# A change to a kernel

A Trainium2 kernel in Tile. Each change is traced through the code before it is run; then its result is given, and at the end why.

## The inputs

From the reference program:

~~~python
D_MODEL = 1024
BATCH = 1
SEQ = 2048
DEPTH = 2
CHUNK = 64
MIX_WIDTH = D_MODEL
ATT_HEADS = 8
ATT_HEAD_DIM = 64
ATT_WIDTH = ATT_HEADS * ATT_HEAD_DIM
LEFT_CHUNKS = 8
BAND = (LEFT_CHUNKS + 1) * CHUNK
REL_CLIP = 256
RET_HEADS = 4
RET_HEAD_DIM = 128
RET_WIDTH = RET_HEADS * RET_HEAD_DIM
SPLIT_WIDTHS = (ATT_WIDTH, ATT_WIDTH, ATT_WIDTH, ATT_WIDTH,
                RET_WIDTH, RET_WIDTH, RET_WIDTH, RET_WIDTH)
IN_WIDTH = sum(SPLIT_WIDTHS)
EPS = 1e-6
ROPE_BASE = 10000.0
NEG_INF = -1e30
kernel_name = "hybrid_chunked_attn_retention"
_drawn_inputs = setup_inputs
def setup_inputs(seed: int = 0) -> dict:
    key = jax.random.key(seed)
    kx, kg, ki, ko, kb, kf = jax.random.split(key, 6)
    x = jax.random.normal(kx, (BATCH, SEQ, D_MODEL), jnp.float32)
    positions = jnp.arange(SEQ, dtype=jnp.int32)
    norm_gain = 1.0 + 0.02 * jax.random.normal(kg, (DEPTH, D_MODEL), jnp.float32)
    w_in = jax.random.normal(ki, (DEPTH, D_MODEL, IN_WIDTH), jnp.float32) * D_MODEL ** -0.5
    w_out = jax.random.normal(ko, (DEPTH, MIX_WIDTH, D_MODEL), jnp.float32) * MIX_WIDTH ** -0.5
    rel_bias = 0.1 * jax.random.normal(kb, (DEPTH, ATT_HEADS, 2 * REL_CLIP + 1), jnp.float32)
    final_gain = 1.0 + 0.02 * jax.random.normal(kf, (D_MODEL,), jnp.float32)
    return {"x": x, "positions": positions, "norm_gain": norm_gain, "w_in": w_in,
            "w_out": w_out, "rel_bias": rel_bias, "final_gain": final_gain}
def setup_inputs(seed=0):
    import zlib
    import numpy as np
    out = dict(_drawn_inputs(seed))
    spreads = {}
    factors = {'rel_bias': 8.0, 'final_gain': 2.703}
    for name, (base, spread) in spreads.items():
        noise = np.random.default_rng([zlib.crc32(name.encode()), seed]).standard_normal(out[name].shape)
        drawn = base * np.exp(spread * noise) if base else spread * noise
        out[name] = __import__('jax').numpy.asarray(drawn.astype(out[name].dtype))
    for name, factor in factors.items():
        out[name] = (out[name] * factor).astype(out[name].dtype)
    return out
~~~

## The kernel

This version passes the check below.

~~~python
from contextlib import ExitStack
import concourse.bass as bass
import concourse.tile as tile
from concourse import mybir
from concourse.masks import make_identity
from concourse._compat import with_exitstack
F16 = mybir.dt.float16
BF16 = mybir.dt.bfloat16
F32 = mybir.dt.float32
I32 = mybir.dt.int32
AF = mybir.ActivationFunctionType
ALU = mybir.AluOpType
AX = mybir.AxisListType
PSUM = bass.MemoryType.PSUM
DRAM = bass.MemoryType.DRAM
P = 128
EPS = 1e-6
SQRT_HALF_PI = 1.5707963267948966
RELW = 767
NEG = -1e20
@with_exitstack
def hybrid_trunk(ctx: ExitStack, tc: tile.TileContext, x, pos, gain, w_in, w_out, rel, fgain,
                 invf, dmask, dcol, out):
    nc = tc.nc
    SEQ, D = x.shape
    DEPTH = w_in.shape[0]
    KT = D // P
    NT = SEQ // P
    NS = SEQ // 512
    NSW = 4
    act, dve, pool, pe, sp = nc.scalar, nc.vector, nc.gpsimd, nc.tensor, nc.sync
    E = mybir.EngineType
    cp = ctx.enter_context(tc.tile_pool(name="cp", bufs=1))
    b1 = ctx.enter_context(tc.tile_pool(name="b1", bufs=1))
    b2 = ctx.enter_context(tc.tile_pool(name="b2", bufs=2))
    b3 = ctx.enter_context(tc.tile_pool(name="b3", bufs=3))
    hp = ctx.enter_context(tc.tile_pool(name="hp", bufs=NS))
    w4 = ctx.enter_context(tc.tile_pool(name="w4", bufs=5))
    gp = ctx.enter_context(tc.tile_pool(name="gp", bufs=5))
    dp = ctx.enter_context(tc.tile_pool(name="dp", bufs=1, space=DRAM))
    psD = ctx.enter_context(tc.tile_pool(name="psD", bufs=2, space=PSUM))
    psS = ctx.enter_context(tc.tile_pool(name="psS", bufs=1, space=PSUM))
    psR = ctx.enter_context(tc.tile_pool(name="psR", bufs=2, space=PSUM))
    ctx.enter_context(tc.manual_schedule(engines={E.PE, E.DVE, E.Activation, E.Pool}))
    warm = cp.tile([P, 1], F32, tag="warm", name="warm")
    pool.memset(warm, 0.0)
    act.activation(warm, warm, AF.Exp)
    ones = cp.tile([P, P], BF16, tag="ones", name="ones")
    pool.memset(ones, 1.0)
    ident = cp.tile([P, P], F32, tag="ident", name="ident")
    make_identity(nc, ident)
    mhalf = cp.tile([P, 1], F32, tag="mhalf", name="mhalf")
    pool.memset(mhalf, -0.5)
    gsb = cp.tile([P, DEPTH * KT], F32, tag="gsb", name="gsb")
    invf_sb = cp.tile([P, 1], F32, tag="invf", name="invf_sb")
    msk = cp.tile([P, 4, P], F32, tag="msk", name="msk")
    dcs = cp.tile([P, 12], F32, tag="dcs", name="dcs")
    y_d = [dp.tile([P, D], F32, tag=f"y_d{t}", name=f"y_d{t}") for t in range(NT)]
    x_d = [dp.tile([P, D], F32, tag=f"x_d{t}", name=f"x_d{t}") for t in range(NT)]
    tab_d = [dp.tile([2, P, 512], F32, tag=f"tab{n}", name=f"tab{n}") for n in range(NS)]
    TWO_PI = 6.283185307179586
    P1 = TWO_PI * 4096.0
    PA, PB, PC, PD = 25600.0, 134.0, 1.921875, 84.0 / 16384.0
    PE_ = P1 - PA - PB - PC - PD
    QA = 6.28125
    QB = round((TWO_PI - QA) * 2.0 ** 21) / 2.0 ** 21
    QC = TWO_PI - QA - QB
    MAGIC = 12582912.0
    PI_CL = 3.14159250259399414
    def tables(n):
        T = n
        pi = b1.tile([P, 256], I32, tag="raw", name=f"pi{n}")
        for hf in range(2):
            o = n * 512 + hf * 256
            sp.dma_start(pi[hf * 64:(hf + 1) * 64, :], pos[None, o:o + 256].to_broadcast([64, 256]))
        wk = w4.tile([P, 4, 256], F32, tag="w4", name=f"rtw{T}")
        ang, k, r, k2 = (wk[:, i, :] for i in range(4))
        dve.tensor_copy(ang, pi)
        dve.tensor_scalar(ang, ang, invf_sb[:, 0:1], None, op0=ALU.mult)
        def rnd(dst, src, mul):
            dve.tensor_scalar(dst, src, mul, MAGIC, op0=ALU.mult, op1=ALU.add)
            dve.tensor_scalar(dst, dst, -MAGIC, None, op0=ALU.add)
        def sub(dst, kk, c):
            dve.scalar_tensor_tensor(out=dst, in0=kk, scalar=-c, in1=dst, op0=ALU.mult, op1=ALU.add)
        rnd(k, ang, 1.0 / P1)
        for c in (PA, PB, PC):
            sub(ang, k, c)
        yield
        dve.scalar_tensor_tensor(out=r, in0=k, scalar=-(PD + PE_), in1=ang, op0=ALU.mult, op1=ALU.add)
        rnd(k2, r, 1.0 / TWO_PI)
        sub(ang, k2, QA)
        sub(ang, k, PD)
        sub(ang, k2, QB)
        sub(ang, k, PE_)
        sub(ang, k2, QC)
        yield
        dve.tensor_scalar(ang, ang, PI_CL, -PI_CL, op0=ALU.min, op1=ALU.max)
        dve.tensor_scalar(k, ang, SQRT_HALF_PI, -TWO_PI, op0=ALU.is_gt, op1=ALU.mult)
        dve.scalar_tensor_tensor(out=k, in0=ang, scalar=SQRT_HALF_PI, in1=k, op0=ALU.add, op1=ALU.add)
        dve.tensor_scalar(k, k, PI_CL, -PI_CL, op0=ALU.min, op1=ALU.max)
        act.activation(r, ang, AF.Sin)
        act.activation(k2, k, AF.Sin)
        dve.tensor_scalar(ang, r, -1.0, None, op0=ALU.mult)
        yield
        for hf in range(2):
            sl = slice(hf * 64, hf * 64 + 64)
            cs = slice(hf * 256, hf * 256 + 256)
            sp.dma_start(tab_d[n][0, 0:64, cs], k2[sl, :])
            sp.dma_start(tab_d[n][0, 64:128, cs], k2[sl, :])
            sp.dma_start(tab_d[n][1, 0:64, cs], ang[sl, :])
            sp.dma_start(tab_d[n][1, 64:128, cs], r[sl, :])
        tab_done[0] = True
        yield
    def pow2_scale(mx, lo, nm):
        e = b2.tile([P, 1], I32, tag="p2e", name=f"e{nm}")
        s = b2.tile([P, 1], I32, tag="p2s", name=f"s{nm}", bufs=8)
        i = b2.tile([P, 1], I32, tag="p2i", name=f"i{nm}", bufs=24)
        if lo is not None:
            dve.tensor_scalar(mx, mx, lo, None, op0=ALU.max)
        dve.tensor_scalar(e, mx.bitcast(I32), 0x7F800000, None, op0=ALU.bitwise_and)
        dve.tensor_scalar(i, e, float(14 << 23), None, op0=ALU.subtract)
        dve.tensor_scalar(s, e, -1.0, float(268 << 23), op0=ALU.mult, op1=ALU.add)
        return s.bitcast(F32), i.bitcast(F32)
    def mul_cols(tag, a, b, c, nm, bufs=4):
        t_ = b2.tile([P, 1], F32, tag=tag, name=f"{tag}{nm}", bufs=bufs)
        if b is None:
            pool.tensor_scalar(t_, a, c, None, op0=ALU.mult)
        else:
            pool.tensor_scalar(t_, a, c, None, op0=ALU.mult)
            pool.tensor_tensor(t_, t_, b, op=ALU.mult)
        return t_
    hT = {}
    def rms(xt, scale, nm, junk, on_dve=False):
        ss = b2.tile([P, 1], F32, tag="ss", name=f"ss{nm}")
        if on_dve:
            dve.tensor_tensor_reduce(out=junk, in0=xt, in1=xt, scale=1.0, scalar=0.0, op0=ALU.mult, op1=ALU.add,
                                     accum_out=ss)
        else:
            act.activation(junk, xt, AF.Square, accum_out=ss)
        dve.tensor_scalar(ss, ss, 1.0 / (D * scale * scale), EPS / (scale * scale), op0=ALU.mult, op1=ALU.add)
        rs = b2.tile([P, 1], F32, tag="rs", name=f"rs{nm}")
        pool.tensor_tensor(rs, ss, mhalf, op=ALU.pow)
        return rs
    def norm(l, t, xt, xr, psum, on_dve=False):
        n, a = divmod(t, 4)
        if a == 0:
            hT[l, n] = (hp.tile([P, KT, 512], F16, tag="hTh", name=f"hTh{l}_{n}"),
                        hp.tile([P, KT, 512], F16, tag="hTl", name=f"hTl{l}_{n}"))
        hh, hl = hT[l, n]
        nm = f"n{l}_{t}"
        if xr is None:
            rs = rms(xt, 1024.0, nm, psS.tile([P, D], F32, tag=psum, name=f"pj{nm}"), on_dve)
            xr = xt
        else:
            rs = rms(xt, 1024.0, nm, xr, on_dve)
        yield
        act.activation(xr, xt, AF.Copy, scale=rs[:, 0:1])
        yield
        pt = psS.tile([P, KT, P], F32, tag=psum, name=f"pt{nm}")
        transpose_split(xr, hh[:, :, a * P:(a + 1) * P], hl[:, :, a * P:(a + 1) * P], pt)
        yield
    def transpose_split(src, dh, dl, pt):
        for kt in range(KT):
            pe.transpose(pt[:, kt, :], src[:, kt * P:(kt + 1) * P], ident)
        act.activation(dh, pt, AF.Copy)
        dve.tensor_tensor(dl, pt, dh, op=ALU.subtract)
    TSEC = (0, 1, 4, 5)
    VSEC = (2, 6, 3, 7)
    def load_sec(src, nm, halves=False):
        v = src.rearrange("(k p) c -> p k c", p=P)
        if not halves:
            st = w4.tile([P, KT, P], F32, tag="w4", name=f"st{nm}")
            sp.dma_start(st, v)
            return [(st, 0, KT)]
        h = KT // 2
        st = [b2.tile([P, h, P], F32, tag=("rot2", "rot3")[i], name=f"st{nm}_{i}") for i in range(2)]
        for i in range(2):
            sp.dma_start(st[i], v[:, i * h:(i + 1) * h, :])
        return [(st[i], i * h, (i + 1) * h) for i in range(2)]
    def gained(sts, l, on_dve=False):
        eng = dve if on_dve else pool
        for (st, k0, k1) in sts:
            eng.tensor_tensor(st, st, gsb[:, l * KT + k0:l * KT + k1, None].to_broadcast([P, k1 - k0, P]), op=ALU.mult)
    def absmax(sts, nm):
        m1 = b2.tile([P, len(sts)], F32, tag="m1", name=f"m1{nm}", bufs=4)
        for i, (st, k0, k1) in enumerate(sts):
            dve.tensor_reduce(m1[:, i:i + 1], st.rearrange("p k c -> p (k c)"), axis=AX.X, op=ALU.max,
                              apply_absolute_value=True)
        if len(sts) == 2:
            dve.tensor_tensor(m1[:, 0:1], m1[:, 0:1], m1[:, 1:2], op=ALU.max)
        return m1[:, 0:1]
    def lowp(m1, nm):
        mb = b2.tile([P, 1], BF16, tag="mb", name=f"mb{nm}", bufs=4)
        dve.tensor_copy(mb, m1)
        return mb
    def allsum(mb, nm):
        ps = psR.tile([P, 512], F32, tag="small", name=f"ms{nm}")
        pe.matmul(ps[:, 0:1], ones, mb, start=True, stop=True)
        m2 = b2.tile([P, 1], F32, tag="m2", name=f"m2{nm}")
        dve.tensor_scalar(m2, ps[:, 0:1], 2.0 ** -20, None, op0=ALU.max)
        return m2
    def convert(sts, dh, dl, s_):
        for (st, k0, k1) in sts:
            act.activation(dh[:, k0:k1, :], st, AF.Copy, scale=s_[:, 0:1])
        yield
        for (st, k0, k1) in sts:
            dve.scalar_tensor_tensor(out=dl[:, k0:k1, :], in0=st, scalar=s_[:, 0:1], in1=dh[:, k0:k1, :],
                                     op0=ALU.mult, op1=ALU.subtract)
        yield
    class Grp:
        tdone = 0
        vdone = 0
    def prep_T(l, s, g, halves=False):
        nm = f"T{l}_{s}"
        g.h = b3.tile([P, 4, KT, P], F16, tag="wh", name=f"wh{nm}")
        g.l = b3.tile([P, 4, KT, P], F16, tag="wl", name=f"wl{nm}")
        sv, iv = [None] * 4, [None] * 4
        c0 = s * P
        sts = [load_sec(w_in[l, :, TSEC[0] * 512 + c0:TSEC[0] * 512 + c0 + P], f"{nm}0", halves)]
        yield
        for j in range(4):
            if j < 3:
                o = TSEC[j + 1] * 512 + c0
                sts.append(load_sec(w_in[l, :, o:o + P], f"{nm}{j + 1}", halves))
            gained(sts[j], l, (l, s, j) == (0, 0, 0))
            yield
            yield
            m1 = lowp(absmax(sts[j], f"{nm}{j}"), f"{nm}{j}")
            yield
            yield
            m = allsum(m1, f"{nm}{j}")
            sv[j], iv[j] = pow2_scale(m, None, f"{nm}{j}")
            yield from convert(sts[j], g.h[:, j], g.l[:, j], sv[j])
            g.tdone = j + 1
            if j == 1:
                g.negc = mul_cols("negc", iv[0], iv[1], -(2.0 ** 9), nm)
                g.cinv = mul_cols("cinv", sv[0], sv[1], 2.0 ** -9, nm)
            if j == 2:
                g.urq = mul_cols("urq", iv[2], None, 2.0 ** -10, nm)
            if j == 3:
                g.urk = mul_cols("urk", iv[3], None, 2.0 ** -10, nm)
    def prep_V(l, s, g):
        nm = f"V{l}_{s}"
        g.vh = b3.tile([P, KT, 512], F16, tag="wh", name=f"wh{nm}")
        g.vl = b3.tile([P, KT, 512], F16, tag="wl", name=f"wl{nm}")
        c0 = s * P
        sts = []
        def ld(j):
            o = VSEC[j] * 512 + c0
            sts.append(load_sec(w_in[l, :, o:o + P], f"{nm}{j}"))
        def cv(j, s_):
            return convert(sts[j], g.vh[:, :, j * P:(j + 1) * P], g.vl[:, :, j * P:(j + 1) * P], s_)
        ld(0)
        ld(1)
        yield
        iv = [None] * 3
        for j in range(2):
            gained(sts[j], l)
            yield
            yield
            m1 = lowp(absmax(sts[j], f"{nm}{j}"), f"{nm}{j}")
            yield
            yield
            m = allsum(m1, f"{nm}{j}")
            sv, iv[j] = pow2_scale(m, None, f"{nm}{j}")
            yield from cv(j, sv)
            ld(2 + j)
        gained(sts[2], l)
        yield
        yield
        m2 = absmax(sts[2], f"{nm}2")
        gained(sts[3], l)
        yield
        yield
        m3 = absmax(sts[3], f"{nm}3")
        dve.tensor_tensor(m2, m2, m3, op=ALU.max)
        m2 = lowp(m2, f"{nm}2")
        yield
        yield
        m = allsum(m2, f"{nm}2")
        sv, iv[2] = pow2_scale(m, None, f"{nm}2")
        g.urv = mul_cols("urv", iv[1], None, 2.0 ** -10, nm)
        g.ugh = mul_cols("ugh", iv[2], None, 2.0 ** -11, nm)
        g.ka = mul_cols("ka", iv[0], iv[2], 2.0 ** -19, nm)
        gk = mul_cols("gqk", iv[2], dcs[:, 4 + s:5 + s], 2.0 ** -11, nm)
        dve.tensor_tensor(gk, gk, gk, op=ALU.mult)
        dve.reciprocal(gk, gk)
        g.ra = mul_cols("ra", gk, dcs[:, 8 + s:9 + s], 1.0, nm)
        g.re = mul_cols("re", gk, None, EPS, nm)
        yield from cv(2, sv)
        yield from cv(3, sv)
        g.vdone = 4
    def prep_Omax(l, go):
        nm = f"O{l}"
        mm = b2.tile([P, 1], F32, tag="omax", name=f"omax{nm}")
        st = load_sec(w_out[l, :, 0:P], f"{nm}m0")
        for j in range(KT):
            yield
            m1 = absmax(st, f"{nm}m{j}")
            if j + 1 < KT:
                st = load_sec(w_out[l, :, (j + 1) * P:(j + 2) * P], f"{nm}m{j + 1}")
            if j == 0:
                dve.tensor_copy(mm, m1)
            else:
                dve.tensor_tensor(mm, mm, m1, op=ALU.max)
        mm = lowp(mm, nm)
        yield
        yield
        m = allsum(mm, nm)
        sv, iv = pow2_scale(m, None, nm)
        go.os = b2.tile([P, 1], F32, tag="o_s", name=f"o_s{l}")
        go.oi = b2.tile([P, 1], F32, tag="o_i", name=f"o_i{l}")
        dve.tensor_copy(go.os, sv)
        dve.tensor_copy(go.oi, iv)
        yield
    def prep_O(l, c, g, go):
        nm = f"O{l}_{c}"
        g.vh = b3.tile([P, KT, 512], F16, tag="wh", name=f"wh{nm}")
        g.vl = b3.tile([P, KT, 512], F16, tag="wl", name=f"wl{nm}")
        sts = [load_sec(w_out[l, :, c * 512:c * 512 + P], f"{nm}0")]
        yield
        for j in range(4):
            if j < 3:
                o = c * 512 + (j + 1) * P
                sts.append(load_sec(w_out[l, :, o:o + P], f"{nm}{j + 1}"))
            yield from convert(sts[j], g.vh[:, :, j * P:(j + 1) * P], g.vl[:, :, j * P:(j + 1) * P], go.os)
    toep = {}
    def bias_scratch(l, s):
        for hh in range(2):
            h = 2 * s + hh
            d = dp.tile([P * RELW], F32, tag=f"toep{l}_{h}", name=f"toep{l}_{h}")
            sp.dma_start(d.rearrange("(p w) -> p w", w=RELW),
                         rel[l * 8 + h:l * 8 + h + 1, :].to_broadcast([P, RELW]))
            toep[l, h] = d
        yield
    def bias_tiles(l, s, g):
        g.bias = []
        for hh in range(2):
            h = 2 * s + hh
            bt = b3.tile([P, 640], F32, tag="bias", name=f"bias{l}_{h}", bufs=4)
            sp.dma_start(bt, toep[l, h][127:127 + P * (RELW - 1)].rearrange("(p w) -> p w", w=RELW - 1)[:, 0:640])
            pool.memset(bt[0:64, 576:640], NEG)
            pool.memset(bt[64:128, 0:64], NEG)
            dve.tensor_scalar(bt, bt, g.cinv[:, 0:1], None, op0=ALU.mult)
            g.bias.append(bt)
            yield
    ring = {"pend": None}
    deferred = []
    def later(k, fn):
        deferred.append([k, fn])
    def tick():
        due = []
        for d in deferred:
            d[0] -= 1
            if d[0] <= 0:
                due.append(d)
        for d in due:
            deferred.remove(d)
            d[1]()
    class St:
        pass
    def dense_T(l, s, n, g, st):
        hh, hl = hT[l, n]
        nm = f"{l}_{s}_{n}"
        st.tabc = b1.tile([P, 512], F32, tag="tabc", name=f"tabc{nm}")
        st.tabs = b1.tile([P, 512], F32, tag="tabs", name=f"tabs{nm}")
        for j in range(4):
            if j == 2:
                while (l, s, n) == (0, 0, 0) and not tab_done[0]:
                    pull(1)
                sp.dma_start(st.tabc, tab_d[n][0])
                sp.dma_start(st.tabs, tab_d[n][1])
            ps = psD.tile([P, 512], F32, tag="dense", name=f"dT{nm}_{j}")
            while g.tdone <= j:
                pull(1)
            if (l, s, n, j) == (0, 0, 0, 0):
                for a in range(4):
                    cs = slice(a * P, (a + 1) * P)
                    yield
                    m = 0
                    for kt in range(KT):
                        for (w_, h_) in ((g.h, hh), (g.h, hl), (g.l, hh)):
                            pe.matmul(ps[:, cs], w_[:, j, kt, :], h_[:, kt, cs], start=(m == 0), stop=(m == 23))
                            m += 1
            m = 24 if (l, s, n, j) == (0, 0, 0, 0) else 0
            for kt in range(KT if m == 0 else 0):
                for (w_, h_) in ((g.h, hh), (g.h, hl), (g.l, hh)):
                    pe.matmul(ps, w_[:, j, kt, :], h_[:, kt, :], start=(m == 0), stop=(m == 23))
                    m += 1
                    if m in (8, 16):
                        yield
            if j == 0:
                st.q = b2.tile([P, 2, 512], F16, tag="q", name=f"q{nm}")
                qh = b1.tile([P, 512], F16, tag="qh", name=f"qh{nm}")
                ql = b1.tile([P, 512], F16, tag="ql", name=f"ql{nm}")
                act.activation(qh, ps, AF.Copy, scale=2.0 ** -16)
                dve.scalar_tensor_tensor(out=ql, in0=ps, scalar=2.0 ** -16, in1=qh, op0=ALU.mult, op1=ALU.subtract)
                sp.dma_start(st.q[0:64, 0, :], qh[0:64, :])
                sp.dma_start(st.q[64:128, 1, :], qh[64:128, :])
                sp.dma_start(st.q[64:128, 0, :], ql[0:64, :])
                sp.dma_start(st.q[0:64, 1, :], ql[64:128, :])
            elif j == 1:
                st.k = b3.tile([P, 2, 512], F16, tag="k", name=f"k{nm}")
                st.kl = b3.tile([P, 512], F16, tag="kl", name=f"kl{nm}")
                kh = b1.tile([P, 512], F16, tag="qh", name=f"kh{nm}")
                act.activation(kh, ps, AF.Copy, scale=2.0 ** -16)
                dve.scalar_tensor_tensor(out=st.kl, in0=ps, scalar=2.0 ** -16, in1=kh, op0=ALU.mult, op1=ALU.subtract)
                for hx in range(2):
                    for half in range(2):
                        sp.dma_start(st.k[half * 64:half * 64 + 64, hx, :], kh[hx * 64:hx * 64 + 64, :])
            else:
                u = g.urq if j == 2 else g.urk
                raw = b1.tile([P, 512], F32, tag="raw", name=f"raw{nm}_{j}")
                swp = b1.tile([P, 512], F32, tag="swp", name=f"swp{nm}_{j}")
                rot = b2.tile([P, 512], F32, tag=f"rot{j}", name=f"rot{nm}_{j}")
                act.activation(raw, ps, AF.Copy, scale=u[:, 0:1])
                sp.dma_start(swp[0:64, :], raw[64:128, :])
                sp.dma_start(swp[64:128, :], raw[0:64, :])
                def mul(rot=rot, raw=raw, swp=swp):
                    pool.tensor_tensor(rot, raw, st.tabc, op=ALU.mult)
                    pool.tensor_tensor(swp, swp, st.tabs, op=ALU.mult)
                def add(rot=rot, swp=swp):
                    dve.tensor_tensor(rot, rot, swp, op=ALU.add)
                later(1, mul)
                later(3, add)
                if j == 2:
                    st.rq = rot
                else:
                    st.rk = rot
            yield
    def dense_V(l, s, n, g, st):
        hh, hl = hT[l, n]
        nm = f"{l}_{s}_{n}"
        st.vh = b3.tile([P, 4, P], F16, tag="vh", name=f"vh{nm}")
        st.vl = b3.tile([P, 4, P], F16, tag="vl", name=f"vl{nm}")
        st.rv, st.g = [], []
        while g.vdone < 4:
            pull(1)
        for a in range(4):
            ps = psD.tile([P, 512], F32, tag="dense", name=f"dV{nm}_{a}")
            m = 0
            for kt in range(KT):
                for (w_, h_) in ((g.vh, hh), (g.vl, hh), (g.vh, hl)):
                    pe.matmul(ps, h_[:, kt, a * P:(a + 1) * P], w_[:, kt, :], start=(m == 0), stop=(m == 23))
                    m += 1
                    if m in (8, 16):
                        yield
            rv = gp.tile([P, P], F32, tag="rv", name=f"rv{nm}_{a}")
            gt = gp.tile([P, 256], F32, tag="gt", name=f"gt{nm}_{a}")
            act.activation(st.vh[:, a, :], ps[:, 0:P], AF.Copy, scale=2.0 ** -16)
            act.activation(gt, ps[:, 256:512], AF.Tanh, scale=g.ugh[:, 0:1])
            act.activation(rv, ps[:, P:256], AF.Copy, scale=g.urv[:, 0:1])
            dve.scalar_tensor_tensor(out=st.vl[:, a, :], in0=ps[:, 0:P], scalar=2.0 ** -16, in1=st.vh[:, a, :],
                                     op0=ALU.mult, op1=ALU.subtract)
            dve.scalar_tensor_tensor(out=gt, in0=gt, scalar=1.0, in1=ps[:, 256:512], op0=ALU.add, op1=ALU.mult)
            st.rv.append(rv)
            st.g.append(gt)
            yield
    def attention(l, s, n, g, st, prev):
        units = []
        for a in range(4):
            for hx in range(2):
                units.append((a, hx))
        ya = {}
        def qk(a, hx):
            u = St()
            u.a, u.hx = a, hx
            nm = f"{l}_{s}_{n}_{a}_{hx}"
            u.nm = nm
            w1 = (4 - a) * P if n > 0 else 0
            w2 = (a + 1) * P
            u.W = w1 + w2
            base = 512 - w1
            S = psS.tile([P, 1024], F32, tag="S", name=f"S{nm}")
            cs = slice(a * P, (a + 1) * P)
            pieces = []
            if w1:
                pieces.append((prev, a * P, 512, base))
            pieces.append((st, 0, w2, 512))
            r = slice(hx * 64, hx * 64 + 64)
            for (q_, c0, c1, o) in pieces:
                pe.matmul(S[:, o:o + c1 - c0], st.q[:, hx, cs], q_.k[:, hx, c0:c1], start=True, stop=False)
            for (q_, c0, c1, o) in pieces:
                pe.matmul(S[:, o:o + c1 - c0], st.q[r, hx, cs], q_.kl[r, c0:c1], start=False, stop=True)
            sb = b1.tile([P, 640], F32, tag="sb", name=f"sb{nm}")
            nm_ = b2.tile([P, 1], F32, tag="nmx", name=f"nmx{nm}")
            dve.tensor_tensor_reduce(out=sb[:, 0:u.W], in0=S[:, base:512 + w2], in1=g.bias[hx][:, 640 - u.W:640],
                                     scale=g.negc[:, 0:1], scalar=3.0e38, op0=ALU.add, op1=ALU.min, accum_out=nm_)
            u.p = b1.tile([P, 640], F32, tag="p", name=f"p{nm}")
            u.l = b2.tile([P, 1], F32, tag="l", name=f"l{nm}")
            act.activation(u.p[:, 0:u.W], sb[:, 0:u.W], AF.Exp, bias=nm_[:, 0:1], scale=-1.0, accum_out=u.l)
            return u
        def tp(u):
            nb = u.W // P
            pt = psS.tile([P, KT, P], F32, tag="pt", name=f"pt{u.nm}")
            for b in range(nb):
                pe.transpose(pt[:, b, :], u.p[:, b * P:(b + 1) * P], ident)
            u.ph = b1.tile([P, 5, P], F16, tag="ph", name=f"ph{u.nm}")
            u.pl = b1.tile([P, 5, P], F16, tag="pl", name=f"pl{u.nm}")
            u.r = b2.tile([P, 1], F32, tag="rl", name=f"rl{u.nm}")
            dve.reciprocal(u.r, u.l)
            dve.tensor_tensor(u.r, u.r, g.ka, op=ALU.mult)
            act.activation(u.ph[:, 0:nb, :], pt[:, 0:nb, :], AF.Copy, scale=2.0 ** 14)
            dve.scalar_tensor_tensor(out=u.pl[:, 0:nb, :], in0=pt[:, 0:nb, :], scalar=2.0 ** 14, in1=u.ph[:, 0:nb, :],
                                     op0=ALU.mult, op1=ALU.subtract)
        def pv(u):
            nb = u.W // P
            t = 4 * n + u.a
            o = psR.tile([P, 512], F32, tag="small", name=f"o{u.nm}")
            vs = slice(u.hx * 64, u.hx * 64 + 64)
            for b in range(nb):
                tk = t - nb + 1 + b
                q_ = st if tk // 4 == n else prev
                a_ = tk % 4
                pe.matmul(o[:, 0:64], u.ph[:, b, :], q_.vh[:, a_, vs], start=(b == 0), stop=False)
                pe.matmul(o[:, 0:64], u.ph[:, b, :], q_.vl[:, a_, vs], start=False, stop=False)
                pe.matmul(o[:, 0:64], u.pl[:, b, :], q_.vh[:, a_, vs], start=False, stop=(b == nb - 1))
            if u.hx == 0:
                ya[u.a] = b2.tile([P, P], F32, tag="ya", name=f"ya{u.nm}")
            y = ya[u.a]
            dve.scalar_tensor_tensor(out=y[:, vs], in0=o[:, 0:64], scalar=u.r[:, 0:1], in1=st.g[u.a][:, vs],
                                     op0=ALU.mult, op1=ALU.mult)
            if u.hx == 1:
                sp.dma_start(y_d[t][:, s * P:(s + 1) * P], y)
        ret = retention(l, s, n, g, st)
        for i, (a, hx) in enumerate(units):
            u = qk(a, hx)
            yield
            if ring["pend"] is not None:
                ring["pend"]()
            if i % 2 == 1:
                next(ret, None)
            yield
            tp(u)
            if i % 2 == 0:
                next(ret, None)
            ring["pend"] = lambda u=u: pv(u)
            yield
    def retention(l, s, n, g, st):
        for a in range(4):
            t = 4 * n + a
            nm = f"{l}_{s}_{t}"
            cs = slice(a * P, (a + 1) * P)
            last = t == NT - 1
            r1 = psR.tile([P, 512], F32, tag="small", name=f"r1{nm}")
            pe.matmul(r1[:, 0:P], st.rk[:, cs], st.rq[:, cs], start=True, stop=True)
            dT = b1.tile([P, P], F32, tag="dT", name=f"dT{nm}")
            if not last:
                pe.transpose(r1[:, P:2 * P], st.rk[:, cs], ident)
                kt_ = b1.tile([P, P], F32, tag="ktok", name=f"ktok{nm}")
                act.activation(kt_, r1[:, P:2 * P], AF.Copy, scale=dcs[:, s:s + 1])
            dve.tensor_tensor(dT, r1[:, 0:P], msk[:, s, :], op=ALU.mult)
            yield
            r2 = psR.tile([P, 512], F32, tag="small", name=f"r2{nm}")
            pe.matmul(r2[:, 0:P], dT, st.rv[a], start=True, stop=(t == 0))
            if t > 0:
                pe.matmul(r2[:, 0:P], st.rq[:, cs], ring["state"], start=False, stop=True)
            if not last:
                pe.matmul(r2[:, P:2 * P], kt_, st.rv[a], start=True, stop=True)
                ns = b2.tile([P, P], F32, tag="state", name=f"state{nm}")
                if t > 0:
                    dve.scalar_tensor_tensor(out=ns, in0=ring["state"], scalar=(1.0 - 2.0 ** (-5 - s)) ** P,
                                             in1=r2[:, P:2 * P], op0=ALU.mult, op1=ALU.add)
                else:
                    dve.tensor_copy(ns, r2[:, P:2 * P])
                ring["state"] = ns
            ss = b2.tile([P, 1], F32, tag="rss", name=f"rss{nm}")
            sq = b1.tile([P, P], F32, tag="rsq", name=f"rsq{nm}")
            act.activation(sq, r2[:, 0:P], AF.Square, accum_out=ss)
            dve.tensor_scalar(ss, ss, g.ra[:, 0:1], g.re[:, 0:1], op0=ALU.mult, op1=ALU.add)
            pool.tensor_tensor(ss, ss, mhalf, op=ALU.pow)
            def fin(t=t, a=a, r2=r2, ss=ss, nm=nm):
                y = b2.tile([P, P], F32, tag="yr", name=f"yr{nm}")
                dve.scalar_tensor_tensor(out=y, in0=r2[:, 0:P], scalar=ss[:, 0:1], in1=st.g[a][:, P:256],
                                         op0=ALU.mult, op1=ALU.mult)
                sp.dma_start(y_d[t][:, 512 + s * P:512 + (s + 1) * P], y)
            later(1, fin)
            yield
    def y_load(l, t):
        u = St()
        u.nm = f"y{l}_{t}"
        u.t = t
        u.y = w4.tile([P, D], F32, tag="w4", name=f"yy{u.nm}")
        sp.dma_start(u.y, y_d[t])
        return u
    def x_load(l, u):
        u.x = w4.tile([P, D], F32, tag="w4", name=f"xx{u.nm}")
        sp.dma_start(u.x, x[u.t * P:(u.t + 1) * P, :] if l == 0 else x_d[u.t])
    def y_scale(u, go):
        m = b2.tile([P, 1], F32, tag="ym", name=f"ym{u.nm}")
        dve.tensor_reduce(m, u.y, axis=AX.X, op=ALU.max, apply_absolute_value=True)
        sy, iy = pow2_scale(m, 2.0 ** -80, u.nm)
        act.activation(u.y, u.y, AF.Copy, scale=sy[:, 0:1])
        u.sc = b2.tile([P, 1], F32, tag="osc", name=f"osc{u.nm}")
        dve.tensor_tensor(u.sc, iy, go.oi, op=ALU.mult)
    def y_split(u):
        u.h = b1.tile([P, KT, P], F16, tag=("raw", "tabc")[u.t % 2], name=f"yh{u.nm}")
        u.lo = b1.tile([P, KT, P], F16, tag=("swp", "tabs")[u.t % 2], name=f"yl{u.nm}")
        transpose_split(u.y, u.h, u.lo, psS.tile([P, KT, P], F32, tag="pt", name=f"pt{u.nm}"))
    def final(t, xt):
        junk = psS.tile([P, D], F32, tag="S", name=f"fj{t}")
        rs = rms(xt, 1.0, f"f{t}", junk)
        yield
        dve.scalar_tensor_tensor(out=xt, in0=xt, scalar=rs[:, 0:1], in1=ring["fg"], op0=ALU.mult, op1=ALU.mult)
        sp.dma_start(out[t * P:(t + 1) * P, :], xt)
        yield
        yield
    def wout(l, go, gc, us):
        pnorm = None
        for t in range(NT):
            u = us[t]
            for i in range(6):
                c = i // 3
                if i == 0 and t + 1 < NT:
                    y_scale(us[t + 1], go)
                if i == 1 and ring["pend"] is not None and ring["att_done"]:
                    ring["pend"]()
                    ring["pend"] = None
                if i in (1, 3) and pnorm is not None:
                    next(pnorm)
                if i == 1 and t + 1 < NT:
                    x_load(l, us[t + 1])
                if i == 3 and t + 1 < NT:
                    y_split(us[t + 1])
                if i == 4 and t + 2 < NT:
                    us.append(y_load(l, t + 2))
                if i == 5 and pnorm is not None:
                    next(pnorm)
                if i % 3 == 0:
                    ps = psD.tile([P, 512], F32, tag="dense", name=f"dO{l}_{t}_{c}")
                for m in range(8 * (i % 3), 8 * (i % 3) + 8):
                    kt, w = divmod(m, 3)
                    h_, w_ = ((u.h, gc[c].vh), (u.h, gc[c].vl), (u.lo, gc[c].vh))[w]
                    pe.matmul(ps, h_[:, kt, :], w_[:, kt, :], start=(m == 0), stop=(m == 23))
                if i % 3 == 2:
                    xs = u.x[:, c * 512:(c + 1) * 512]
                    dve.scalar_tensor_tensor(out=xs, in0=ps, scalar=u.sc[:, 0:1], in1=xs, op0=ALU.mult, op1=ALU.add)
                if i < 5:
                    yield
            if l + 1 < DEPTH:
                sp.dma_start(x_d[t], u.x)
                pnorm = norm(l + 1, t, u.x, None, "S")
            else:
                pnorm = final(t, u.x)
            yield
        if pnorm is not None:
            for _ in pnorm:
                pass
        yield
    bg = []
    def push(gen, steps):
        bg.append([gen, steps])
    def pull(k):
        for _ in range(k):
            assert bg or k > 100
            while bg:
                try:
                    next(bg[0][0])
                    bg[0][1] -= 1
                    break
                except StopIteration:
                    bg.pop(0)
    def drain(gen):
        for _ in gen:
            pass
    groups = {}
    def grp(l, s):
        if (l, s) not in groups:
            groups[l, s] = Grp()
        return groups[l, s]
    def run(gen, att, thirds):
        left = thirds
        for _ in gen:
            tick()
            if att[0] is not None and next(att[0], att) is att:
                att[0] = None
            ring["att_done"] = att[0] is None
            todo = sum(max(b[1], 0) for b in bg)
            if todo == 0 and bg:
                todo = 1
            if bg:
                pull(-(-todo // max(left, 1)))
            left -= 1
    tab_done = [False]
    def norms_from_input(ts):
        for t in ts:
            xt = w4.tile([P, D], F32, tag="w4", name=f"xin{t}")
            sp.dma_start(xt, x[t * P:(t + 1) * P, :])
            sq = w4.tile([P, D], F32, tag="w4", name=f"sq{t}")
            yield
            yield from norm(0, t, xt, sq, "pt")
    xa = b3.tile([P, 2, D], F32, tag="wh", name="xa")
    xb = b3.tile([P, 2, D], F32, tag="wl", name="xb")
    xs0 = [xa[:, 0, :], xa[:, 1, :], xb[:, 0, :], xb[:, 1, :]]
    sp.dma_start(xs0[0], x[0:P, :])
    g00 = grp(0, 0)
    pT = prep_T(0, 0, g00)
    next(pT)
    sp.dma_start(gsb, gain)
    for t in range(1, 4):
        sp.dma_start(xs0[t], x[t * P:(t + 1) * P, :])
    n0 = norm(0, 0, xs0[0], w4.tile([P, D], F32, tag="w4", name="sqp0"), "pt", True)
    next(n0)
    next(n0)
    for _ in range(4):
        next(pT)
    next(n0)
    while g00.tdone < 1:
        next(pT)
    sp.dma_start(invf_sb, invf)
    sp.dma_start(msk, dmask)
    sp.dma_start(dcs, dcol)
    def start():
        for t in range(1, 4):
            yield from norm(0, t, xs0[t], w4.tile([P, D], F32, tag="w4", name=f"sqp{t}"), ("pt", "S")[t % 2], True)
        yield
    states = {}
    st0 = St()
    states[0, 0, 0] = st0
    d0 = dense_T(0, 0, 0, g00, st0)
    next(d0)
    next(d0)
    sg = start()
    for t in range(1, 4):
        next(sg)
        next(sg)
        next(sg)
        next(d0)
    push(pT, 17)
    push(prep_V(0, 0, g00), 22)
    push(tables(0), 4)
    push(bias_scratch(0, 0), 1)
    push(bias_tiles(0, 0, g00), 2)
    for n in range(1, NS):
        push(norms_from_input(range(4 * n, 4 * n + 4)), 16)
        push(tables(n), 4)
    att = [None]
    for l in range(DEPTH):
        gO = [Grp(), Grp()]
        go = Grp()
        for s in range(NSW):
            g = grp(l, s)
            for n in range(NS):
                first = (l, s, n) == (0, 0, 0)
                if not first:
                    st = St()
                    states[l, s, n] = st
                    dT = dense_T(l, s, n, g, st)
                else:
                    st, dT = st0, d0
                if n == 0 and not first:
                    push(bias_scratch(l, s), 1)
                    push(bias_tiles(l, s, g), 2)
                if n == min(1, NS - 1):
                    if s + 1 < NSW:
                        push(prep_T(l, s + 1, grp(l, s + 1)), 25)
                    else:
                        push(prep_O(l, 0, gO[0], go), 9)
                if n == min(2, NS - 1) and s == 0:
                    push(prep_Omax(l, go), 11)
                run(dT, att, 24)
                if n == NS - 1:
                    if s + 1 < NSW:
                        push(prep_V(l, s + 1, grp(l, s + 1)), 22)
                    else:
                        push(prep_O(l, 1, gO[1], go), 9)
                run(dense_V(l, s, n, g, st), att, 12)
                if att[0] is not None:
                    drain(att[0])
                att = [attention(l, s, n, g, st, states.get((l, s, n - 1)))]
        pull(1000)
        if l + 1 == DEPTH:
            ring["fg"] = b3.tile([P, D], F32, tag="wh", name="fg")
            sp.dma_start(ring["fg"], fgain.to_broadcast([P, D]))
        us = [y_load(l, 0)]
        x_load(l, us[0])
        us.append(y_load(l, 1))
        y_scale(us[0], go)
        y_split(us[0])
        wo = wout(l, go, gO, us)
        run((next(wo) for _ in range(30)), att, 30)
        if l + 1 < DEPTH:
            push(prep_T(l + 1, 0, grp(l + 1, 0), True), 25)
        run(wo, att, 6 * NT - 30)
        pull(1000)
        if l + 1 < DEPTH:
            push(prep_V(l + 1, 0, grp(l + 1, 0)), 22)
def _consts():
    import numpy as np
    i64 = np.arange(64, dtype=np.float32)
    lin = i64 * np.float32(1.0 / 63.0)
    lin[-1] = 1.0
    inv = np.float32(1.0) / (10000.0 ** lin.astype(np.float64)).astype(np.float32)
    invf = np.concatenate([inv, inv]).astype(np.float32)[:, None]
    g = 1.0 - 2.0 ** (-5.0 - np.arange(4, dtype=np.float64))
    sc = 128.0 ** -0.5
    j = np.arange(128)[:, None]
    i = np.arange(128)[None, :]
    dmask = np.zeros((128, 4, 128))
    dcol = np.zeros((128, 12))
    p = np.arange(128)
    for h in range(4):
        m = g[h] ** (np.abs(i - j) - (i + 1.0)) * sc
        dmask[:, h] = np.where(j // 64 <= i // 64, m, 0.0)
        dcol[:, h] = g[h] ** (127.0 - p) * sc
        dcol[:, 4 + h] = g[h] ** (p + 1.0)
        dcol[:, 8 + h] = g[h] ** (2.0 * (p + 1.0)) / 128.0
    return invf, dmask.astype(np.float32), dcol.astype(np.float32)
def arrays_of(inputs):
    import numpy as np
    x = np.ascontiguousarray(inputs["x"])
    a = {"x": x[0], "pos": np.ascontiguousarray(inputs["positions"])}
    gain = np.asarray(inputs["norm_gain"])
    dep, d = gain.shape
    a["gain"] = np.ascontiguousarray(gain.reshape(dep, d // 128, 128).transpose(2, 0, 1).reshape(128, -1))
    a["w_in"] = np.ascontiguousarray(inputs["w_in"])
    a["w_out"] = np.ascontiguousarray(inputs["w_out"])
    rb = np.asarray(inputs["rel_bias"]).reshape(dep * 8, 513)
    a["rel"] = np.ascontiguousarray(np.concatenate([np.repeat(rb[:, 512:], 383, axis=1), rb[:, :128:-1]], axis=1))
    a["fgain"] = np.ascontiguousarray(inputs["final_gain"]).reshape(1, -1)
    a["invf"], a["dmask"], a["dcol"] = _consts()
    return a
def kernel(**inputs):
    import numpy as _np
    import concourse.bacc as _bacc
    import concourse.tile as _tile
    from concourse import mybir as _mybir
    from concourse.bass_utils import run_bass_kernel_spmd as _run
    nc = _bacc.Bacc("TRN2", target_bir_lowering=False, num_devices=1)
    arrays, args = {}, []
    for name, a in arrays_of(inputs).items():
        arrays[f"in_{name}_dram"] = a
        args.append(nc.dram_tensor(f"in_{name}_dram", a.shape, _mybir.dt.from_np(a.dtype), kind="ExternalInput").ap())
    shape = arrays["in_x_dram"].shape
    args.append(nc.dram_tensor("out_0_dram", shape, _mybir.dt.from_np(_np.dtype("float32")), kind="ExternalOutput").ap())
    with _tile.TileContext(nc) as tc:
        hybrid_trunk(tc, *args)
    r = _run(nc, [arrays], core_ids=[0])
    return r.results[0]["out_0_dram"][None]
~~~

## The check

Each version is built for the chip and then run in the instruction-level simulator with its race detector on. The run must end, and the outputs must be finite and agree with the reference within bounds. A version can fail by a data race, a semaphore race, a deadlock, NaN or inf, wrong values, a read of memory that it has not written, or a refusal by the build. The simulator fills memory that was never written with NaN and refuses most reads of bytes that still belong to an earlier tile. Tile gives a tile its slot at its first write; tiles of one tag take their slots in the order in which the code first writes them, while other ready work may be reordered; a deadlock over slots is found when the kernel is built.

## Change 1, to the kernel above

~~~diff
--- before.py
+++ after.py
@@ -228,6 +228,7 @@
             m1 = lowp(absmax(sts[j], f"{nm}{j}"), f"{nm}{j}")
             yield
             yield
+            yield
             m = allsum(m1, f"{nm}{j}")
             sv[j], iv[j] = pow2_scale(m, None, f"{nm}{j}")
             yield from convert(sts[j], g.h[:, j], g.l[:, j], sv[j])
@@ -261,6 +262,7 @@
             m1 = lowp(absmax(sts[j], f"{nm}{j}"), f"{nm}{j}")
             yield
             yield
+            yield
             m = allsum(m1, f"{nm}{j}")
             sv, iv[j] = pow2_scale(m, None, f"{nm}{j}")
             yield from cv(j, sv)
@@ -275,6 +277,7 @@
         m3 = absmax(sts[3], f"{nm}3")
         dve.tensor_tensor(m2, m2, m3, op=ALU.max)
         m2 = lowp(m2, f"{nm}2")
+        yield
         yield
         yield
         m = allsum(m2, f"{nm}2")
@@ -591,7 +594,7 @@
         dve.tensor_reduce(m, u.y, axis=AX.X, op=ALU.max, apply_absolute_value=True)
         sy, iy = pow2_scale(m, 2.0 ** -80, u.nm)
         act.activation(u.y, u.y, AF.Copy, scale=sy[:, 0:1])
-        u.sc = b2.tile([P, 1], F32, tag="osc", name=f"osc{u.nm}")
+        u.sc = b2.tile([P, 1], F32, tag="osc", name=f"osc{u.nm}", bufs=4)
         dve.tensor_tensor(u.sc, iy, go.oi, op=ALU.mult)
     def y_split(u):
         u.h = b1.tile([P, KT, P], F16, tag=("raw", "tabc")[u.t % 2], name=f"yh{u.nm}")
@@ -605,27 +608,37 @@
         sp.dma_start(out[t * P:(t + 1) * P, :], xt)
         yield
         yield
+    def wout_first(l, go, us):
+        us.append(y_load(l, 0))
+        x_load(l, us[0])
+        us.append(y_load(l, 1))
+        for _ in range(3):
+            yield
+        y_scale(us[0], go)
+        yield
+        yield
+        y_split(us[0])
+        y_scale(us[1], go)
+        yield
     def wout(l, go, gc, us):
         pnorm = None
         for t in range(NT):
             u = us[t]
             for i in range(6):
                 c = i // 3
-                if i == 0 and t + 1 < NT:
-                    y_scale(us[t + 1], go)
                 if i == 1 and ring["pend"] is not None and ring["att_done"]:
                     ring["pend"]()
                     ring["pend"] = None
-                if i in (1, 3) and pnorm is not None:
+                if i in (1, 3, 5) and pnorm is not None:
                     next(pnorm)
                 if i == 1 and t + 1 < NT:
                     x_load(l, us[t + 1])
                 if i == 3 and t + 1 < NT:
                     y_split(us[t + 1])
-                if i == 4 and t + 2 < NT:
-                    us.append(y_load(l, t + 2))
-                if i == 5 and pnorm is not None:
-                    next(pnorm)
+                    if t + 2 < NT:
+                        us.append(y_load(l, t + 2))
+                if i == 5 and t + 2 < NT:
+                    y_scale(us[t + 2], go)
                 if i % 3 == 0:
                     ps = psD.tile([P, 512], F32, tag="dense", name=f"dO{l}_{t}_{c}")
                 for m in range(8 * (i % 3), 8 * (i % 3) + 8):
@@ -683,12 +696,17 @@
             left -= 1
     tab_done = [False]
     def norms_from_input(ts):
+        xt = {}
+        def ld(t):
+            if t in ts:
+                xt[t] = w4.tile([P, D], F32, tag="w4", name=f"xin{t}")
+                sp.dma_start(xt[t], x[t * P:(t + 1) * P, :])
+        ld(ts[0])
+        yield
         for t in ts:
-            xt = w4.tile([P, D], F32, tag="w4", name=f"xin{t}")
-            sp.dma_start(xt, x[t * P:(t + 1) * P, :])
-            sq = w4.tile([P, D], F32, tag="w4", name=f"sq{t}")
-            yield
-            yield from norm(0, t, xt, sq, "pt")
+            ld(t + 1)
+            yield
+            yield from norm(0, t, xt[t], w4.tile([P, D], F32, tag="w4", name=f"sq{t}"), "pt")
     xa = b3.tile([P, 2, D], F32, tag="wh", name="xa")
     xb = b3.tile([P, 2, D], F32, tag="wl", name="xb")
     xs0 = [xa[:, 0, :], xa[:, 1, :], xb[:, 0, :], xb[:, 1, :]]
@@ -702,7 +720,7 @@
     n0 = norm(0, 0, xs0[0], w4.tile([P, D], F32, tag="w4", name="sqp0"), "pt", True)
     next(n0)
     next(n0)
-    for _ in range(4):
+    for _ in range(5):
         next(pT)
     next(n0)
     while g00.tdone < 1:
@@ -726,14 +744,11 @@
         next(sg)
         next(sg)
         next(d0)
-    push(pT, 17)
-    push(prep_V(0, 0, g00), 22)
+    push(pT, 21)
+    push(prep_V(0, 0, g00), 25)
     push(tables(0), 4)
     push(bias_scratch(0, 0), 1)
     push(bias_tiles(0, 0, g00), 2)
-    for n in range(1, NS):
-        push(norms_from_input(range(4 * n, 4 * n + 4)), 16)
-        push(tables(n), 4)
     att = [None]
     for l in range(DEPTH):
         gO = [Grp(), Grp()]
@@ -751,20 +766,28 @@
                 if n == 0 and not first:
                     push(bias_scratch(l, s), 1)
                     push(bias_tiles(l, s, g), 2)
+                if (l, s) == (0, 0):
+                    if n > 0:
+                        push(tables(n), 4)
+                    if n + 1 < NS:
+                        push(norms_from_input(range(4 * n + 4, 4 * n + 8)), 17)
                 if n == min(1, NS - 1):
                     if s + 1 < NSW:
-                        push(prep_T(l, s + 1, grp(l, s + 1)), 25)
+                        push(prep_T(l, s + 1, grp(l, s + 1)), 29)
                     else:
                         push(prep_O(l, 0, gO[0], go), 9)
                 if n == min(2, NS - 1) and s == 0:
                     push(prep_Omax(l, go), 11)
-                run(dT, att, 24)
+                run(dT, att, 13 if (s, n) == (0, 0) else 24)
                 if n == NS - 1:
                     if s + 1 < NSW:
-                        push(prep_V(l, s + 1, grp(l, s + 1)), 22)
+                        push(prep_V(l, s + 1, grp(l, s + 1)), 25)
                     else:
                         push(prep_O(l, 1, gO[1], go), 9)
-                run(dense_V(l, s, n, g, st), att, 12)
+                if n == NS - 1 and s == NSW - 1:
+                    us = []
+                    push(wout_first(l, go, us), 6)
+                run(dense_V(l, s, n, g, st), att, 24 if n == NS - 1 and s < NSW - 1 else 12)
                 if att[0] is not None:
                     drain(att[0])
                 att = [attention(l, s, n, g, st, states.get((l, s, n - 1)))]
@@ -772,19 +795,18 @@
         if l + 1 == DEPTH:
             ring["fg"] = b3.tile([P, D], F32, tag="wh", name="fg")
             sp.dma_start(ring["fg"], fgain.to_broadcast([P, D]))
-        us = [y_load(l, 0)]
-        x_load(l, us[0])
-        us.append(y_load(l, 1))
-        y_scale(us[0], go)
-        y_split(us[0])
         wo = wout(l, go, gO, us)
         run((next(wo) for _ in range(30)), att, 30)
         if l + 1 < DEPTH:
             push(prep_T(l + 1, 0, grp(l + 1, 0), True), 25)
-        run(wo, att, 6 * NT - 30)
+        run((next(wo) for _ in range(6 * NT - 30 - 6)), att, 6 * NT - 30 - 6)
         pull(1000)
         if l + 1 < DEPTH:
-            push(prep_V(l + 1, 0, grp(l + 1, 0)), 22)
+            pV = prep_V(l + 1, 0, grp(l + 1, 0))
+            next(pV)
+        run(wo, att, 6)
+        if l + 1 < DEPTH:
+            push(pV, 24)
 def _consts():
     import numpy as np
     i64 = np.arange(64, dtype=np.float32)
~~~

### Trace

1. The diff in order.
 - prep_T and prep_V: one more `yield` before each `allsum`. Tags `mb`, `small`, `m2`.
 - y_scale: tag `osc` goes to 4 slots.
 - New `wout_first`: first y/x loads (`w4`), `y_scale`, and `y_split` (`raw`, `swp`, PSUM `pt`).
 - wout: `y_scale` moves to i==5 for t+2, `y_load` to i==3.
 - norms_from_input: input load one ahead (`w4`).
 - Prologue: five pT steps instead of four, and new step counts.
 - Main loop: tables(n) and norms pushed per n, and changed pacing.
 - Layer end: the last 6 wout steps run after `pull(1000)`, and prep_V is started early.

2. Extra yields. The first statement after the new pause is `m = allsum(m1, ...)`. `mb` has 4 slots, and one preparation runs at a time because `pull` advances only `bg[0]`. The prologue formerly stopped after the yield just before `allsum`. With `range(5)` it stops at the same point. prep_T now yields 1+4*(2+3+2)=29 times, the declared 29. prep_V yields 1+14+7+4=26 against the declared 25. Does the shortfall starve anything? `while g.vdone < 4: pull(1)` forces completion, and `if todo == 0 and bg: todo = 1` pulls on. Harmless.

3. Are the norms of n=1 finished before `hh, hl = hT[l, n]`? No guard exists, so the pacing decides. For (0,0,0), d0 has five nexts in the prologue, reaching the end of j=0, and 9 yields remain. At j==2, `while ... not tab_done[0]: pull(1)` runs pT, prep_V and tables(0) through their fourth step. Left over are 1+2 bias steps and 17 norm steps, 20 in all. Six bodies remain with left=10..5 and pull 2 each, giving 12. dense_V has 12 bodies for the other 8. The norms yield 1+4*(1+3)=17, exact, and the last transposes come before the 17th yield. hT[0,1] is complete in program order.

4. Is tab_d[n] written before dense_T(0,0,n) loads it at j==2, now that tables(n) is pushed only at n?
 - n=1: todo is 4+17+29=50, so ceil(50/24)=3 per body. Six bodies precede j==2, giving 18 pulls. The table stores are the fourth.
 - n=2: the queue is first drained by left=1 of the earlier dense_V. Todo is 4+17+11=32, 2 per body, giving about 12 pulls. Stored in time.
 - n=3: todo is 4, one pull per body. The finished Omax generator (8+2+1=11 yields, exact) is popped inside the same pull, so tables(3) stores at body 4, before the j==2 code after body 6. The margin is two bodies.

 Tile then sees write before read and adds the wait. The norms for n=2 and n=3 also finish by left=1.

5. tables uses `raw` (one slot) for `pi`. Can it land between a dense_T raw and its deferred `mul`? `pi` is written and read in the first table step, at body 1, while that dense_T's raw appears at j==2. The previous n's muls fired one tick after registration. No overlap.

6. wout_first follows prep_O(l,1) in the queue. Its `y_split(us[0])` is its step 6, after nine prep_O steps. Does it take `swp` before the deferred `later(3, add)` of dense_T j=3? That add is emitted on the second dense_V tick. At ceil(15/12)=2 pulls per body and fewer later, the split comes many bodies on. `raw` was released by `mul` earlier. Both tiles are 2048 bytes per partition, as the tag holds. `pt` is consumed within `tp` and within `transpose_split`, so no open user is crossed.

7. Does an early y_load read an unwritten part of y_d? y_d[0] and y_d[1] receive their s=3 columns from attention n=0, drained two chunks earlier, with its last pending pv run by attention n=1. Later, y_load(2) is at t=0 and y_load(15) at t=13, i==3, wout step about 81. Attention n=3 needs 24 bodies and its last pend fires at t=4, i==1. x_load at l=1 reads x_d[t], written in layer 0. Nothing is read early.

8. wout walk. Entering: us[0] scaled and split, us[1] scaled. t=0: i==1 loads x1, i==3 splits y1 and appends y2, i==5 scales y2. t=1, i==3 splits y2. t=13 loads y15 and scales it, t=14 splits it, t=15 does none. `osc`: at i==5 the new u.sc is written before u.sc of t is last used, so t, t+1 and t+2 are live, three of 4 slots. pnorm still gets its three nexts at 1, 3 and 5.

9. `w4`, five slots. At t=1, i==3, x0 (its norm ends at i==5), x1 and x2 are live and y3 comes in. y2 was just split, so all its readers are emitted. At most four are live with uses still to come, hence no slot cycle. norms_from_input holds xt[t], xt[t+1] and sq, three.

10. Layer end. 30+60=90 nexts pause wout at the end of t=14. `pull(1000)` finishes prep_T, which needs the third `wh` slot beside O0 and O1. `next(pV)` only issues ld(0) and ld(1). With x14 and x15 that is four in `w4`, and t=15 loads nothing. pV's first `wh` write is a convert, pulled only after wout ends, so O0's slot is releasable. The last layer skips it, and `fg` comes after pull(1000) as before.

11. prep_V now spreads over dense_V(3) at 24, leaving about half for the next n=0. Bias tiles queue behind it, vdone forces it, and the 12 dense_V bodies cover 3 bias steps before attention n=0 reads `g.bias`. V(s+1) takes the `wh` slot of T(s), whose last matmuls are already emitted.

12. Space, bytes per partition: hp 65536, wh+wl 49152, other b3 25600, w4 20480, b1 19456, b2 large 15360, gp 7680, cp about 3040, some 108 columns at 32 each 3456. Total is about 209760 against about 212,800. The growth is two columns. It fits.

13. No new operand type or engine appears. The riskiest access is the load of tab_d[3] at j==2, closed by four one-step pulls within six bodies. Next is the unguarded hT[0,1], closed by 20 steps against 12+8 pulls. The forecast is a version that builds, ends and agrees.

Verdict before the run: it passes the check (chance of passing: 88 in 100).

### Result

The version passed the check.

## Why change 1 passed

A near version deadlocked:

~~~text
DeadlockException: Deadlock detected!
Tile bias1_2_16795 (needed by I-16796, InstDMACopy from kernel.py::344) is waiting for a slot of tag 'bias' of pool 'b3' (bufs=4); all of that tag's slots are held by bias0_6_9380, bias0_7_9412, bias1_0_14106, bias1_1_14120.
Tile stT1_01_1_12705 (needed by I-12707, InstDMACopy from kernel.py::178) is waiting for a slot of tag 'rot3' of pool 'b2' (bufs=2); all of that tag's slots are held by rot0_3_3_3_11331, stT1_00_1_12683.
Tile stT1_01_0_12704 (needed by I-12706, InstDMACopy from kernel.py::178) is waiting for a slot of tag 'rot2' of pool 'b2' (bufs=2); all of that tag's slots are held by rot0_3_3_2_11237, stT1_00_0_12682.
[cut]
~~~

From that version to this one:

~~~diff
--- before.py
+++ after.py
@@ -595,5 +595,5 @@
         sy, iy = pow2_scale(m, 2.0 ** -80, u.nm)
         act.activation(u.y, u.y, AF.Copy, scale=sy[:, 0:1])
-        u.sc = b2.tile([P, 1], F32, tag="osc", name=f"osc{u.nm}")
+        u.sc = b2.tile([P, 1], F32, tag="osc", name=f"osc{u.nm}", bufs=4)
         dve.tensor_tensor(u.sc, iy, go.oi, op=ALU.mult)
     def y_split(u):
~~~

The riskiest place is the `osc` column, because `y_scale` moved. At `if i == 5 and t + 2 < NT:` it writes `u.sc` of t+2. The line that still reads `u.sc` of t, `in0=ps, scalar=u.sc[:, 0:1], in1=xs`, comes later in that same step. Both are DVE instructions, and `manual_schedule` lists DVE, so the code's order stands.

Tiles t, t+1 and t+2 are therefore live together. With the default two slots, the write for t+2 waits for a read behind it on its own engine. This happens first at t=0 of layer 0. `bufs=4` exceeds the three needed. The kernel before the change scaled t+1 at `i == 0`, so two slots sufficed there.

The near version differs only in that argument and deadlocked in the build. The printed part of its message does not name `osc`; it is cut. The waits it lists are likely downstream of the stall. `bias0_6`, `bias0_7`, `rot0_3_3_2` and `rot0_3_3_3` belong to layer 0's last attention and retention, whose 24 steps run inside `wout`. DVE stuck at step 5 would leave them held, and the later `bias1_2`, `stT1_01_0` and `stT1_01_1` waiting. The rule that a slot is given at first write, in code order, is the check's.

The trace in hindsight. The forecast was right. Step 8 decided it: three `osc` tiles live against four slots, with the new one written before the oldest is last used. One count in step 4 is false: for n=1 the pace is recomputed in every body, so the six bodies before j==2 pull 3, 3, 2, 2, 2 and 2, which is 14 pulls and not 18. Only four are needed for the table stores, so its conclusion stands. The rest of the recount agrees: 29 and 26 yields, 20 steps against 12+8 pulls, `tables(3)` stored at body 4 before the load after body 6, the last pending call at t=4, and 108 columns inside a total of 209760 bytes. The pass settles, for the build and the simulator, the unguarded `hT[0,1]` of step 3, the `tab_d` order of step 4, the `w4` count of steps 9 and 10 and the space sum of step 12. A run on a chip is not run.

To carry over. When a producer of a pooled tile is moved earlier in a software-pipelined loop on a manually scheduled engine, count the tiles of its tag live at the new first write, including the one whose last read follows in the same step, and compare that with the tag's `bufs`.
